# A change to a kernel

A Trainium2 kernel in raw Bass. Each change is traced through the code before it is run; then its result is given, and at the end why.

## The inputs

From the reference program:

~~~python
D_MODEL = 1024
BATCH = 1
SEQ = 256
DEPTH = 2
HEAD_DIM = 64
ATT_HEADS = D_MODEL // 128
ATT_WIDTH = ATT_HEADS * HEAD_DIM
DILATED_CONFIGS = ((128, 1), (512, 4), (2048, 16))
BLOCK = 128
ROPE_THETA = 10000.0
RWKV_HEAD = 64
RWKV_HEADS = D_MODEL // 128
RWKV_WIDTH = RWKV_HEADS * RWKV_HEAD
DECAY_LORA = 64
AAA_LORA = 64
GATE_LORA = 128
RWKV_COLS = 3 * RWKV_WIDTH + DECAY_LORA + AAA_LORA + GATE_LORA
GMLP_CHUNK = 128
GMLP_GROUPS = 8
GMLP_WIDTH = D_MODEL // 2
GMLP_GROUP_DIM = GMLP_WIDTH // GMLP_GROUPS
N_BRANCH = 3
IN_COLS = 3 * ATT_WIDTH + RWKV_COLS + 2 * GMLP_WIDTH + N_BRANCH * D_MODEL
D_FF = 2816
CONV_WIDTH = 3
RMS_EPS = 1e-6
LN_EPS = 1e-5
GN_EPS = 64e-5
N_HEADS = 8
KV_HEADS = 2
GROUP = N_HEADS // KV_HEADS
Q_DIM = N_HEADS * HEAD_DIM
KV_DIM = KV_HEADS * HEAD_DIM
WINDOW = 128
NUM_BUCKETS = 32
MAX_DISTANCE = 128
CONV_DIM = 512
CONV_WIDTH_2 = 31
N_BRANCHES = 2
GATE_DIM = N_BRANCHES * D_MODEL
PLE_DIM = 256
NEG_INF = -1e9
def setup_inputs(seed=0):
    out = dict(first_inputs(seed))
    for name, value in second_inputs(seed + 1).items():
        if name != "x":
            out[name + "_2"] = value
    return out
def setup_inputs(seed=0):
    import zlib
    import numpy as np
    out = dict(_drawn_inputs(seed))
    spreads = {}
    factors = {'norm_mix': 3.244,
     'rwkv_w_up': 8.0,
     'rwkv_a0': 8.0,
     'rwkv_k_k': 6.893,
     'rwkv_k_a': 5.451,
     'rwkv_gn_w': 8.0,
     'rwkv_gn_b': 8.0,
     'gmlp_ln_g': 8.0,
     'gmlp_ln_b': 8.0,
     'gmlp_b_s': 6.561,
     'ffn_conv_b': 8.0,
     'rel_bias_2': 8.0,
     'norm_ffn1_2': 5.476,
     'norm_mix_2': 6.201,
     'q_norm_2': 8.0,
     'k_norm_2': 8.0,
     'sink_2': 8.0,
     'conv_b_2': 12.279,
     'conv_ln_g_2': 20.535,
     'conv_ln_b_2': 20.197,
     'norm_ffn2_2': 6.141,
     'norm_pe_2': 64.0}
    for name, (base, spread) in spreads.items():
        noise = np.random.default_rng([zlib.crc32(name.encode()), seed]).standard_normal(out[name].shape)
        drawn = base * np.exp(spread * noise) if base else spread * noise
        out[name] = __import__('jax').numpy.asarray(drawn.astype(out[name].dtype))
    for name, factor in factors.items():
        out[name] = (out[name] * factor).astype(out[name].dtype)
    return out
~~~

## The kernel

This version passes the check below. Parts that the changes do not touch are left out, as marked.

~~~python
import math
from contextlib import ExitStack
import numpy as np
import concourse.bass as bass
from concourse import mybir
from concourse.alu_op_type import AluOpType as ALU
ACT = mybir.ActivationFunctionType
AX = mybir.AxisListType
F32 = mybir.dt.float32
F32R = mybir.dt.float32r
MUL, ADD, SUB, MAX, MIN = ALU.mult, ALU.add, ALU.subtract, ALU.max, ALU.min
S = 256
D = 1024
KD = 8
FF = 2816
KF = 22
L = 2
BT = 8
FIRST = 16
SUMMED = 5
CW, CV = 31, 20
NT1 = 58 * 8 + 24 * 4 + 64 + 44 * 8 + 22 * 8
NT2 = 2 * (44 * 8 + 22 * 8) + 30 * 8 + 32 + 32 + 64 + 64 + 16
NBLK = L * (NT1 + NT2) // BT
NABLK = L * 48 * 8 // BT
CB = BT * 128
RAW, HL, RAWA = 7, 5, 2
U0 = 16512
KB = 1024
I_RWKV = 1536
I_GMLP = I_RWKV + 1792
I_GATE = I_GMLP + 1024
# ... lines 33 to 38 left out
PARG = [("norm_final", 8), ("c", 8)]
def par_columns():
    at, n = {}, 0
    for l in range(L):
        for name, w in PAR1 + PAR2:
            at[name, l] = (n, w)
            n += w
    for name, w in PARG:
        at[name, 0] = (n, w)
        n += w
    return at, n
PARC, NPAR = par_columns()
CST = [("ident", 128), ("bo", 128), ("bom", 128), ("ones", 128), ("one", 1), ("mhalf", 1), ("eps6", 1), ("eps5", 1),
       ("epsg", 1), ("cos", 256), ("sin", 256),
       ("bias1", 256), ("lvl", 6 * 64), ("mk", 256)]
CSTC = {}
# ... lines 55 to 58 left out
NCST = _n
# ... lines 60 to 106 left out
    def __init__(self, handle, step=1):
        self.handle, self.step, self.n, self.at = handle, step, 0, {}
class Done:
    def __init__(self, instruction, banks):
        self.instruction, self.banks = instruction, banks
    def then_inc(self, sig, *names, frees=None):
        sig.n += sig.step
        for name in names:
            sig.at[name] = sig.n
        if frees is not None:
            self.banks.freed[frees] = (sig, names[0])
        if self.instruction is not None:
            self.instruction.then_inc(sig.handle, sig.step)
class Banks:
    def __init__(self, aps):
        self.aps, self.of, self.freed = aps, {}, {}
        self.restart()
    def restart(self):
        self.last, self.turn = [None] * len(self.aps), {}
    def take(self, pool, use):
        n = self.turn[pool] = (self.turn.get(pool, -1) + 1) % len(pool)
        before, self.last[pool[n]] = self.last[pool[n]], use
        self.of[use] = pool[n]
        return before
    def __call__(self, use):
        return self.aps[self.of[use]]
class Line:
    def __init__(self, e, banks):
        self.e, self.banks, self.seen = e, banks, {}
    def wait_ge(self, sig, name=None):
        if name is None:
            v = sig.n
        else:
            assert self.e is None or name in sig.at, name
            v = sig.at.get(name, 0)
        if v > self.seen.get(id(sig), 0):
            self.seen[id(sig)] = v
            if self.e is not None:
                self.e.wait_ge(sig.handle, v)
    def done(self, f):
        return Done(None if self.e is None else f(self.e), self.banks)
    def dma(self, out, in_):
        return self.done(lambda e: e.dma_start(out, in_))
    def mm(self, out, l, r, start, stop):
        return self.done(lambda e: e.matmul(out, l, r, start=start, stop=stop, skip_group_check=True))
    def tp(self, out, in_, ident):
        n = in_.shape[0]
        return self.done(lambda e: e.transpose(out, in_, ident[0:n, 0:n]))
    def tt(self, out, a, b, op):
        return self.done(lambda e: e.tensor_tensor(out, a, b, op))
    def ts(self, out, a, s1, s2, o0, o1=None):
        if o1 is None:
            return self.done(lambda e: e.tensor_scalar(out, a, s1, None, o0))
        return self.done(lambda e: e.tensor_scalar(out, a, s1, s2, o0, o1))
    def stt(self, out, a, s, b, o0, o1):
        return self.done(lambda e: e.scalar_tensor_tensor(out=out, in0=a, scalar=s, in1=b, op0=o0, op1=o1))
    def copy(self, out, in_):
        return self.done(lambda e: e.tensor_copy(out, in_))
    def recip(self, out, in_):
        return self.done(lambda e: e.reciprocal(out, in_))
    def reduce(self, out, in_, op, negate=False):
        return self.done(lambda e: e.tensor_reduce(out, in_, AX.X, op, negate=negate))
    def scan(self, out, a, b, s, o0, o1):
        return self.done(lambda e: e.tensor_tensor_scan(out, a, b, s, o0, o1))
    def stats(self, out, in_):
        return self.done(lambda e: e.bn_stats(out, in_))
    def aggr(self, out, in_):
        return self.done(lambda e: e.bn_aggr(out, in_))
    def memset(self, out, v):
        return self.done(lambda e: e.memset(out, v))
    def act(self, out, in_, f, bias=None, scale=1.0, acc=None):
        kw = {}
        if bias is not None:
            kw["bias"] = bias
        if acc is not None:
            kw["accum_out"] = acc
        return self.done(lambda e: e.activation(out, in_, f, scale=scale, **kw))
class Flow:
    def __init__(self, at_block, ada):
        self.n, self.at_block, self.sides, self.flags, self.mods = 0, at_block, {}, set(), set()
        self.pause = self.slow = False
        self.ada = ada_order(self, ada)
        self.sides["ada"] = self.ada
    def tick(self):
        for name in reversed(list(self.sides)):
            if next(self.sides[name], "end") == "end":
                del self.sides[name]
    def tiles(self, n):
        for _ in range(n):
            self.n += 1
            if self.n % BT == 0:
                self.at_block(self.n // BT - 1)
                self.tick()
    def chain(self, name, steps, step, first=False):
        g = self.steps(steps, step)
        if first:
            self.sides = {name: g, **self.sides}
        else:
            self.sides[name] = g
    def steps(self, steps, step):
        for s in steps:
            if s == "next":
                yield
            elif s[0] == "until":
                while s[1] not in self.flags:
                    yield
            elif s[0] == "flag":
                self.flags.add(s[1])
            else:
                step(*s)
    def finish(self, name):
        if name in self.sides:
            for _ in self.sides.pop(name):
                pass
    def until(self, flag):
        while flag not in self.flags:
            self.tick()
    def need(self, l, g):
        self.pause = False
        while (l, g) not in self.mods:
            next(self.ada)
# ... lines 228 to 273 left out
def att1_steps(l):
    return [("scores", 0), "next", ("scores", 1), ("flag", ("qk free", l)), ("max", 0), "next", ("exp", 0), ("max", 1), "next",
            ("divide", 0), ("exp", 1), "next", ("divide", 1), "next", "next", ("turn", 0), "next", ("until", ("ys free", l)), ("out", 0),
            ("turn", 1), "next", ("out", 1)]
def att2_steps(l):
    s = ["next", "next"]
    for p in range(2):
        s += [("scores", p), "next", ("max", p)] + [("out", 0)] * p
        s += ["next", ("exp", p), "next", ("divide", p), "next", "next", ("turn", p), "next"]
    return s + [("out", 1)]
# ... lines 284 to 300 left out
LN_STEPS = [("stats",), "next", ("sqrt",), "next", ("recip",), "next", ("norm",)]
# ... lines 302 to 331 left out
ORDER = main_order()
MAIN, WIDE, GEN, ONE, STAT = (0, 1, 3), (0, 1, 4, 5, 6, 7), (4, 5, 6, 7), (2,), (3,)
CONV, ATT2, FIRST_ADA = (4,), (5, 6, 7, 2), (0,)
Z_PAIRS = (6, 2)
def build(nc, T):
    ctx = ExitStack()
    order, aorder = [], []
    with ctx:
        cur = [U0]
        def place(name, cols, dt=F32, at=None, parts=128):
            if at is None:
                at = cur[0]
                cur[0] += -(-cols * 4 // 32) * 32
            return nc.alloc_sbuf_tensor_at(name, [parts, cols], dt, offset=at)
# ... lines 346 to 351 left out
        cst = place("cst", NCST)
        par = place("par", NPAR)
        mod = place("mod", L * 48)
        sml = place("sml", 256)
        rs_t = place("rs_t", 256)[:, :]
        var_t = place("var_t", 256)[:, :]
        acc_t = [place(f"acc{i}", 512)[:, :] for i in range(2)]
        bs = place("bs", 512)[:, :]
        base = cur[0]
        NU = (229344 - base) // KB
        assert NU >= 107, NU
        ar = place("arena", NU * 256)
        def un(a, n):
            return ar[:, a * 256:(a + n) * 256]
        def alias(name, a, n, dt=F32R):
            return place(name, n * 256, dt, at=base + a * KB)
        def t256(ap, k):
            return ap[k] if isinstance(ap, list) else ap[:, k * 256:(k + 1) * 256]
        def t512(ap, k):
            return ap[:, k * 512:(k + 1) * 512]
        def halves(ap, n):
            return [t256(ap, 2 * k) for k in range(n)], [t256(ap, 2 * k + 1) for k in range(n)]
        def C(name):
            a, w = CSTC[name]
            return cst[:, a:a + w]
        def P(name, l=0, j=0, n=1):
            a, w = PARC[name, l]
            return par[:, a + j:a + j + n]
        def bc(ap, n, shape):
            return ap.unsqueeze(n).broadcast_to(shape)
        def two(ap):
            return ap.rearrange("p (j t) -> p j t", j=2)
        def q4(ap):
            return ap.rearrange("p (m t) -> p m t", m=4)
        def q8(ap):
            return ap.rearrange("p (q t) -> p q t", q=8)
        def by_h(ap, h):
            return ap.rearrange("p (h t) -> p h t", h=h)
        bank = [ctx.enter_context(nc.psum_tensor(f"bank{i}", [128, 512], F32)) for i in range(8)]
# ... lines 391 to 393 left out
        def signal(name, step=1):
            signals.append(Signal(ctx.enter_context(nc.semaphore(name)), step))
            return signals[-1]
# ... lines 397 to 399 left out
        pe_cv, v_cv, a_cv = (signal(f"{e}_conv") for e in ("pe", "dve", "act"))
        pe_ad, v_ad = signal("pe_modulation"), signal("dve_modulation")
        v_ln, a_ln, g_ln = (signal(f"{e}_token_norm") for e in ("dve", "act", "pool"))
        d_raw = [signal(f"dma_raw{i}", 16) for i in range(RAW)]
        d_af = [signal(f"dma_first_ada{i}", 16) for i in range(FIRST)]
        d_ada = [signal(f"dma_ada{i}", 16) for i in range(RAWA)]
        d_c, d_par, d_cst0, d_cst, d_x, d_small, d_b2, d_scr, d_hank, d_p, d_pp, d_pq, d_out = (
            signal(f"dma_{n}", 16) for n in ("c", "par", "cst0", "cst", "x", "small", "bias2", "scr", "hank", "p", "p_out",
                                             "p_back", "out"))
        c_at = PARC["c", 0][0]
        cact = sml[:, 0:8]
        negw0, halfa0 = sml[:, 32:40], sml[:, 40:48]
        gsc, ghalf, omu = sml[:, 112:120], sml[:, 136:144], sml[:, 208:222]
        lora, wsT, lnb = un(45, 4), un(53, 4), un(61, 4)
        w3 = by_h(wsT, 8)
# ... lines 415 to 421 left out
        def shift1(l, k):
            return mod[:, l * 48 + k:l * 48 + k + 1]
        def shift2(l, k):
            return mod[:, l * 48 + 24 + k:l * 48 + 25 + k]
        def next_norm(kind, l):
            gfg = sml[:, 184:192]
            if kind == "wout":
                return ("n2", l), None, None, None
# ... lines 430 to 440 left out
        def out_scale(kind, l, m):
            if kind == "wout":
                return ghalf[:, m:m + 1]
            if kind == "down":
                return mod[:, l * 48 + 40 + m:l * 48 + 41 + m]
            return 0.5
# ... lines 447 to 451 left out
        AR = un(29, 8).rearrange("p (q a t) -> p q a t", a=2, t=128)
# ... lines 453 to 458 left out
        mid = q8(Lc)[:, :, 63:64]
        elm, emid, send, nka = sml[:, 64:68], sml[:, 200:208].unsqueeze(2), sml[:, 72:76], sml[:, 193:197]
        NB, NK = by_h(un(65, 8), 8), by_h(un(73, 8), 8)
        Tm, TTm, Ym = by_h(un(89, 2), 8), by_h(un(91, 2), 8), by_h(un(53, 2), 8)
# ... lines 463 to 468 left out
        PT1 = by_h(un(14, 6), 4)
        nm1, rs1 = sml[:, 80:96], sml[:, 96:112]
        Vt1 = un(20, 4)
        u, vtk = un(89, 4), un(93, 4)
        uv = u.rearrange("p (m c i) -> p m c i", m=4, c=2)
        st6, mv, nmv = sml[:, 120:132], sml[:, 132:136], sml[:, 48:50]
        gr = un(0, 8)
        thr = [rs_t, var_t]
# ... lines 477 to 487 left out
        gA, gC = un(73, 8), un(89, 8)
        rcol = sml[:, 176:178]
        S_ = un(28, 8).rearrange("p (s T k) -> p s T k", s=4, T=2)
        S8 = S_.rearrange("p s T k -> p (s T) k")
        PT2 = un(36, 8).rearrange("p (s a t) -> p s a t", s=4, a=2)
        mx2, nm2, rs2, es2 = sml[:, 144:152], sml[:, 152:160], sml[:, 160:168], sml[:, 168:176]
        cacc, cyc, cy2 = un(16, 4), un(20, 4), un(24, 4)
        diag = [un(62, 2)[:, i * 128:(i + 1) * 128] for i in range(4)]
# ... lines 496 to 498 left out
        def v4(ap):
            return ap.rearrange("p (m T) -> p m T", m=4)
        def ada_source(n, w):
            b, j = divmod(n, BT)
            src = ar[:, b * CB:(b + 1) * CB] if b < FIRST else rada[b % RAWA][:, :]
            return b, src[:, j * 128:(j + w) * 128]
        def ada_acc(i, w):
            return un(73 + 2 * i, 2) if i < 3 else acc_t[i % 2]
        def nothing(*_):
            pass
        def tensor_program(e):
            pe = Line(e, ps)
            def take(pool, use):
                before = ps.take(pool, use)
                if before in ps.freed:
                    pe.wait_ge(*ps.freed[before])
                return ps(use)
            def ada(what, i, l, m0, w, k, n):
                g, j0 = divmod(m0, 8)
                use = ("ada", l, g)
                if what == "direct":
# ... lines 520 to 522 left out
                    pe.wait_ge(d_af[b], ("first ada", b))
                    pe.wait_ge(v_ad, "cact")
                    for j in range(w):
                        x = pe.mm(ps(use)[:, 2 * j:2 * j + 1], src[:, j * 128:(j + 1) * 128], cact[:, k:k + 1],
# ... lines 527 to 529 left out
                elif what == "sum":
                    if j0 == 0 or (l, m0) == (0, 8):
                        take(ONE, use)
                    pe.wait_ge(d_cst0, "cst0")
                    pe.wait_ge(v_ad, ("acc", i, 7))
                    for j in range(w):
                        x = pe.mm(ps(use)[:, 2 * (j0 + j):2 * (j0 + j) + 1], ada_acc(i, w)[:, j * 128:(j + 1) * 128], C("one"),
# ... lines 537 to 539 left out
            def tile(keys):
                b, i = divmod(f.n, BT)
                n = len(keys)
                assert i + n <= BT
                if e is None:
                    order.extend(keys)
                pe.wait_ge(v_main, ("lo", b))
                f.n += n
                cols = slice(i * 128, (i + n) * 128)
                return hi[b % HL][:, cols], lo[b % RAW][:, cols], [("block", b)] if i + n == BT else []
            def h_in(norm):
                return (lambda k: t256(hh, k), lambda k: t256(hl, k), lambda k: pe.wait_ge(v_main, ("h", norm, k)))
# ... lines 552 to 564 left out
            def pair(pool, use, name, l, cols, x, nk=KD):
                o = take(pool, use)
                for j, m in enumerate(cols):
                    proj(t256(o, j), name, l, m, x, nk, [use] if j == len(cols) - 1 else [])
# ... lines 569 to 600 left out
            def ffn_in(i, l, ms, turns):
                outs = [(("f", i, l, m, j), j * FF + m * 128) for m in ms for j in range(2)]
                wide(f"w_ffn{i}_in_2", l, hw, outs, turns, ready=lambda k: pe.wait_ge(v_main, ("h", (f"f{i}", l), k)))
# ... lines 604 to 639 left out
            def rwkv(l):
# ... lines 641 to 654 left out
                def blocks(o, left, right):
                    for h in range(8):
                        for s in range(2):
                            rows = slice(64 * s, 64 * s + 64)
                            i = pe.mm(o[rows, h * 64:(h + 1) * 64], left(h, rows), right(h, rows), True, True)
                    return i
                def n_block(h, rows):
                    return NB[rows, h, rows]
                def x(c):
                    VT = tokV[:, c * 512:(c + 1) * 512]
# ... lines 665 to 677 left out
                def step(what, *q):
# ... lines 679 to 767 left out
                    elif what == "y":
                        c = q[0]
                        VT = tokV[:, c * 512:(c + 1) * 512]
# ... lines 771 to 897 left out
            def ys(sig, name, h=ysh, low=ysl):
                return lambda k: t256(h, k), lambda k: t256(low, k), lambda k: pe.wait_ge(sig, name(k))
# ... lines 900 to 916 left out
            def p_proj(l, pairs):
                for m in pairs:
                    pair(GEN if l else WIDE, ("p proj", l, m), "w_pe_proj_2", l, [("c", (2 * m + j) * 128) for j in range(2)],
                         ys(v_main, lambda k: ("p", l), pfh, pfl), 2)
            def flips(pool, heads):
                for h in heads:
                    o = take(pool, ("bias2", h))
                    pe.wait_ge(d_hank, "hank")
                    pe.mm(o, flip, hank[:, h, :, :].rearrange("p T s -> p (T s)"), True, True).then_inc(pe_main, ("bias2", h))
# ... lines 926 to 1095 left out
mw,
# ... lines 1097 to 1106 left out
        def vector_program(e):
            v = Line(e, ps)
            def split(c):
                if 0 <= c < NBLK:
                    v.wait_ge(a_main, ("hi", c))
                    v.tt(lo[c % RAW][:, :], raw[c % RAW][:, :], hi[c % HL][:, :].bitcast(F32), SUB).then_inc(v_main, ("lo", c))
            def ada(what, i, l, m0, w, k, n):
                if what == "acc":
# ... lines 1115 to 1120 left out
                    if k == 0:
                        v.wait_ge(v_ad, "cact")
                        if i >= 5:
                            v.wait_ge(pe_ad, ("sum", i - 2))
                        x = v.ts(acc, src, cact[:, k:k + 1], None, MUL)
                    else:
                        v.wait_ge(v_ad, ("acc", i, k - 1))
                        x = v.stt(acc, src, cact[:, k:k + 1], acc, MUL, ADD)
                    x.then_inc(v_ad, ("acc", i, k), *([("ada done", b)] if (n + w) % BT == 0 else []))
                elif what == "factor":
                    factor(("n1", 0))
                elif what == "mod":
                    g = m0 // 8
                    v.wait_ge(pe_ad, ("sum", i))
                    v.wait_ge(d_par, "par")
                    v.tt(mod[:, l * 48 + 8 * g:l * 48 + 8 * g + 8],
                         ps(("ada", l, g))[:, 0:16].rearrange("p (j t) -> p j t", t=2)[:, :, 0], P("b_ada", l, 8 * g, 8), ADD).then_inc(
                        v_ad, ("mod", l, g), frees=("ada", l, g))
            f = Flow(lambda b: split(b + HL - 1), ada)
            def factor(norm):
                v.wait_ge(a_main, ("sd", norm))
                v.recip(rs_t, var_t).then_inc(v_main, ("rs", norm))
            def half_factor(norm):
                v.wait_ge(v_main, ("rs", norm))
                v.ts(var_t, rs_t, 0.5, None, MUL).then_inc(v_main, ("half rs", norm))
# ... lines 1146 to 1162 left out
            def gain(norm, l, at, name):
                v.stt(gsc, mod[:, l * 48 + at:l * 48 + at + 8], 1.0, P(name, l, 0, 8), ADD, MUL).then_inc(v_main, ("gain", norm))
            def ffn_sums(item):
                for j in range(2):
                    use, dst = (*item, j), t256(ftmp2[item[3] % 4], j)
                    v.wait_ge(a_main, ("share", *use))
                    v.tt(dst, t256(ps(use), 0), dst, ADD).then_inc(v_main, ("sum", *item), frees=use)
# ... lines 1170 to 1184 left out
            def add_square(norm, m):
                v.wait_ge(a_main, ("sq", norm, m))
                if m > 1:
                    v.wait_ge(v_main, ("sq part", norm, m - 1))
                v.tt(t256(sqb, 0), t256(sqb, 0), t256(sqb, m), ADD).then_inc(
                    v_main, ("sq part", norm, m), *([("sq sum", norm)] if m == SUMMED else []))
                if norm == ("f1", 0):
                    if m > 1:
                        v.wait_ge(v_main, ("fsq part", m - 1))
                    v.tt(t256(ht, 0), t256(ht, 0), t256(ht, m), ADD).then_inc(
                        v_main, ("fsq part", m), *(["fsq sum"] if m == SUMMED else []))
            def updates(kind, l, p, nk):
                both = p == 0 and kind in ("wout", "wo")
                for m in (2 * p, 2 * p + 1):
                    use = (kind, l, m)
                    f.tiles(nk if not both else 2 * nk * (1 - m))
                    v.wait_ge(pe_main, use)
                    x_update(kind, l, m, [t256(ps(use), 0), t256(ps(use), 1)], use)
# ... lines 1203 to 1361 left out
                    elif what == "norm":
                        v.wait_ge(d_small, ("small", l))
                        for c in range(2):
                            vv = vtk[:, c * 512:(c + 1) * 512]
                            v.wait_ge(a_ln, ("norm", l, c))
                            v.tt(vv, vv, lnb[:, 0:512], MUL).then_inc(v_ln)
                            v.wait_ge(v_ln)
                            v.tt(vv, vv, lnb[:, 512:1024], ADD).then_inc(v_ln, ("ln", l, c))
                return step
            def attention1(l):
                def step(what, p):
                    s0, s1 = S0b[p], S1b[p]
                    if what == "scores":
                        for name, dst, bias in (("s0", s0, C("bias1")[:, 128:256]), ("s1", s1, C("bias1"))):
                            for g in range(2):
                                use = (name, l, p, g)
                                w = bias.shape[1]
                                v.wait_ge(pe_at, use)
                                v.stt(dst[:, 2 * g:2 * g + 2, :], by_h(ps(use)[:, 0:2 * w], 2), 0.125, bc(bias, 1, [128, 2, w]),
                                      MUL, ADD).then_inc(v_at, use, frees=use)
                    elif what == "max":
                        v.wait_ge(v_at, ("s1", l, p, 1))
                        v.reduce(nm1[:, 4 * p:4 * p + 4], s0, MAX, True).then_inc(v_at, ("max", l, p, 0))
                        v.reduce(nm1[:, 8 + 4 * p:12 + 4 * p], s1, MAX, True).then_inc(v_at, ("max", l, p, 1))
                    elif what == "divide":
                        for c, s, w in ((0, s0, 128), (1, s1, 256)):
                            r = rs1[:, 8 * c + 4 * p:8 * c + 4 * p + 4]
                            v.wait_ge(a_at, ("exp", l, p, c))
                            v.recip(r, r).then_inc(v_at, ("divide", l, p, c))
                            v.wait_ge(v_at, ("divide", l, p, c))
                            v.tt(s, s, r.unsqueeze(2).broadcast_to([128, 4, w]), MUL).then_inc(v_at, ("p", l, p, c))
                    elif what == "out":
                        use = ("att", l, p)
                        sl = slice(p * 512, (p + 1) * 512)
                        v.wait_ge(a_at, use)
                        v.tt(ysl[:, sl], ps(use), ysh[:, sl].bitcast(F32), SUB).then_inc(v_at, use, frees=use)
                return step
            def attention2(l):
                def step(what, p):
                    sk = P("sink_2", l, 4 * p, 4).unsqueeze(2).broadcast_to([128, 4, 2])
                    if what == "scores":
                        for j in range(2):
                            for g in range(2):
                                use = ("s", l, p, g, j)
                                v.wait_ge(pe_at, use)
                                v.wait_ge(a_main, ("bias2", 7))
                                v.stt(S_[:, 2 * g + j, :, :], ps(use).rearrange("p (T k) -> p T k", T=2), 0.125,
                                      bias2[:, 4 * g + 2 * p + j, :, :], MUL, ADD).then_inc(v_at, use, frees=use)
                    elif what == "max":
                        v.wait_ge(v_at, ("s", l, p, 1, 1))
                        v.reduce(mx2.rearrange("p (s T) -> p s T", s=4), S_, MAX).then_inc(v_at)
                        v.wait_ge(v_at)
                        v.tt(v4(mx2), v4(mx2), sk, MAX).then_inc(v_at)
                        v.wait_ge(v_at)
                        v.ts(nm2, mx2, -1.0, None, MUL).then_inc(v_at, ("max2", l, p))
                        v.wait_ge(v_at)
                        v.tt(v4(es2), v4(nm2), sk, ADD).then_inc(v_at, ("sink", l, p))
                    elif what == "divide":
                        v.wait_ge(a_at, ("exp2", l, p))
                        v.tt(rs2, rs2, es2, ADD).then_inc(v_at)
                        v.wait_ge(v_at)
                        v.recip(rs2, rs2).then_inc(v_at, ("divide2", l, p))
                    elif what == "out":
                        use = ("att2", l, p)
                        sl = slice(p * 512, (p + 1) * 512)
                        v.wait_ge(a_at, use)
                        v.tt(ysl[:, sl], ps(use), ysh[:, sl].bitcast(F32), SUB).then_inc(v_at, use, frees=use)
                return step
            def conv2(l):
                def w(m, j):
                    return P("conv_w_2", l, j * 4 + m)
                def step(what, *q):
                    if what == "taps":
                        pr, j0 = q
                        for j in range(j0, min(j0 + 2, CV)):
                            for m in (pr, pr + 1):
                                o = t256(cacc, m)
                                if j == 0:
                                    v.wait_ge(v_main, ("c", l, m))
                                    x = v.ts(o, Cb[:, m, 0:256], w(m, 0), P("conv_b_2", l, m), MUL, ADD)
                                else:
                                    v.wait_ge(v_cv, ("tap", l, m, j - 1))
                                    x = v.stt(o, Cb[:, m, j:j + 256], w(m, j), o, MUL, ADD)
                                x.then_inc(v_cv, ("tap", l, m, j))
                    elif what == "conv sum":
                        pr = q[0]
                        o = cacc[:, pr * 256:(pr + 2) * 256]
                        v.wait_ge(pe_cv, ("tap", l, pr + 1, CW - 1))
                        v.wait_ge(v_cv, ("tap", l, pr + 1, CV - 1))
                        v.tt(o, o, ps(("conv", l, pr)), ADD).then_inc(v_cv, ("conv sum", l, pr), frees=("conv", l, pr))
                        if pr == 2:
                            v.wait_ge(v_cv, ("conv sum", l, 2))
                            v.tt(cy2[:, 0:512], cacc[:, 0:512], cacc[:, 512:1024], ADD).then_inc(v_cv, ("conv half", l))
                            v.wait_ge(v_cv, ("conv half", l))
                            v.tt(cy2[:, 0:256], cy2[:, 0:256], cy2[:, 256:512], ADD).then_inc(v_cv, ("conv total", l))
                    elif what == "mean":
                        v.wait_ge(pe_cv, ("cmean", l))
                        v.stt(q4(cyc), bc(ps(("cmean", l))[:, 0:256], 1, [128, 4, 256]), -2.0, q4(cacc), MUL, ADD).then_inc(
                            v_cv, ("cmean", l), frees=("cmean", l))
                    elif what == "square":
                        v.wait_ge(a_cv, ("csq", l))
                        v.tt(cy2[:, 0:512], cy2[:, 0:512], cy2[:, 512:1024], ADD).then_inc(v_cv, ("csq half", l))
                        v.wait_ge(v_cv, ("csq half", l))
                        v.tt(cy2[:, 0:256], cy2[:, 0:256], cy2[:, 256:512], ADD).then_inc(v_cv, ("csq total", l))
                    elif what == "norm":
                        v.wait_ge(a_cv, ("crs", l))
                        v.tt(q4(cyc), q4(cyc), bc(cacc[:, 0:256], 1, [128, 4, 256]), MUL).then_inc(v_cv, ("cnorm", l))
                    elif what == "split":
                        for half in range(2):
                            sl = slice(half * 512, (half + 1) * 512)
                            v.wait_ge(a_cv, ("split", l, half))
                            v.tt(ycl[:, sl], cy2[:, sl], ych[:, sl].bitcast(F32), SUB).then_inc(v_cv, ("split", l, half))
                return step
            def rope(l, p):
                o, s = qk[:, p * 512:(p + 1) * 512], sw[:, (p % 2) * 512:(p % 2 + 1) * 512]
                v.wait_ge(a_main, ("swap", l, p))
                v.wait_ge(d_cst, "cst")
                v.tt(two(o), two(o), bc(C("cos"), 1, [128, 2, 256]), MUL).then_inc(v_main, ("cos", l, p))
                v.wait_ge(v_main, ("cos", l, p))
                v.wait_ge(g_main, ("sin", l, p))
                v.tt(o, o, s, ADD).then_inc(v_main, ("qk", l, p))
            def p_low(l):
                v.wait_ge(a_main, ("p", l))
                v.tt(pfl[:, :], pf, pfh[:, :].bitcast(F32), SUB).then_inc(v_main, ("p", l))
            def merge(name, l, m, h, low):
                v.wait_ge(a_main, (name, l, m))
                v.tt(t256(low, m), t256(merged, m), t256(h, m).bitcast(F32), SUB).then_inc(
                    v_main, ("h", ("merged", l), m) if name == "m1" else (name, l, m))
            def ffn_halves(nid, m, x):
                v.wait_ge(a_main, ("act", nid, m))
                v.tt(t256(actl, m), x, t256(acth, m).bitcast(F32), SUB).then_inc(v_main, ("act", nid, m))
            v.wait_ge(a_main, "exp c")
            v.ts(sml[:, 8:16], sml[:, 8:16], 1.0, None, ADD).then_inc(v_ad)
            v.wait_ge(v_ad)
            v.recip(sml[:, 16:24], sml[:, 8:16]).then_inc(v_ad)
            v.wait_ge(v_ad)
            v.wait_ge(d_c, "c")
            v.tt(cact, P("c", 0, 0, 8), sml[:, 16:24], MUL).then_inc(v_ad, "cact")
            v.wait_ge(d_par, "par")
            for l in range(L):
                v.ts(negw0[:, 4 * l:4 * l + 4], P("rwkv_w0", l, 0, 4), -1.0, None, MUL).then_inc(v_main)
                v.ts(halfa0[:, 4 * l:4 * l + 4], P("rwkv_a0", l, 0, 4), 0.5, None, MUL).then_inc(v_main, "negated")
            late = None
            for item in ORDER:
                what, q = item[0], item[1:]
                if what in ("flag", "until", "finish", "pause", "slow"):
                    if what == "flag":
                        f.flags.add(q[0])
                    elif what == "until":
                        f.until(q[0])
                    elif what == "finish":
                        f.finish(q[0])
                    elif what == "pause":
                        f.pause = q[0]
                    else:
                        f.slow = q[0]
                elif what == "pause if":
                    f.pause = q[0] in f.mods
                elif what == "need":
                    f.need(*q)
                elif what == "start1":
                    l = q[0]
                    norm = ("n1", l)
                    f.need(l, 0)
                    f.need(l, 1)
                    f.slow = False
                    v.wait_ge(v_ad, ("mod", l, 1))
                    gain(norm, l, 8, "norm_mix")
                    if l:
                        factor(norm)
                    normed(norm, l, shift1, {1: 1, 3: 2, 5: 3} if l == 0 else (), (3, 6) if l else ())
                    v.ts(omu, P("rwkv_mu", l, 0, 14), -1.0, 1.0, MUL, ADD).then_inc(v_main, ("omu", l))
                elif what == "z first":
                    f.tiles(32)
                elif what == "z":
                    l, p = q
                    if p not in Z_PAIRS:
                        f.tiles(16)
                    for j in range(2):
                        m = 2 * p + j
                        o = t256(ps(item), j)
                        v.wait_ge(a_main, ("z", l, 2 * p + 1))
                        v.stt(z[:, m, 1:256], o[:, 0:255], P("rwkv_mu", l, m), z[:, m, 1:256], MUL, ADD).then_inc(
                            v_main, ("z", l, m), frees=item if j else None)
                elif what == "rwkv":
                    f.chain(item, rwkv_steps(q[0]), rwkv(q[0]))
                elif what == "bias table":
                    v.wait_ge(pe_main, item)
                    v.tt(fb[0:8, :], ps(item)[0:8, :], vmask[0:8, :], ADD).then_inc(v_main, item, frees=item)
                elif what in ("gmlp v", "v"):
                    if what == "v":
                        rope(q[0], 3)
                    f.tiles(32)
                    if what == "gmlp v":
                        v.wait_ge(d_small, ("small", q[0]))
                        v.tt(w3, w3, bc(C("mk")[:, 128:256], 1, [128, 8, 128]), MUL).then_inc(v_main, ("mask", q[0]))
                elif what == "token norm":
                    f.chain(item, LN_STEPS + [("flag", ("ln", q[0]))], token_norm(q[0]))
                elif what in ("gmlp u", "gate"):
                    f.tiles(16)
                elif what == "spatial":
                    l = q[0]
                    for c in range(2):
                        v.wait_ge(pe_main, (what, l, c))
                        v.wait_ge(d_small, ("small", l))
                        s = vtk[:, c * 512:(c + 1) * 512]
                        v.tt(s, ps((what, l, c)), bs, ADD).then_inc(v_main, ("spatial sum", l, c), frees=(what, l, c))
                        v.wait_ge(v_main, ("spatial sum", l, c))
                        v.wait_ge(a_main, ("gmlp u", l, 1))
                        v.tt(uv[:, :, c, :], uv[:, :, c, :], q4(s), MUL).then_inc(v_main, (what, l, c))
                elif what == "gmlp y":
                    l = q[0]
                    v.wait_ge(a_main, ("ys2", l))
                    v.tt(ysl[:, :], u, ysh[:, :].bitcast(F32), SUB).then_inc(v_main, ("ys2", l))
                elif what == "qk":
                    l, p = q
                    f.tiles(16)
                    if p:
                        rope(l, p - 1)
                elif what == "attention1":
                    f.chain(("att1", q[0]), att1_steps(q[0]), attention1(q[0]), True)
                elif what == "branch2":
                    l, p = q
                    f.tiles(8)
                    mg = merged[:, p * 512:(p + 1) * 512]
                    v.wait_ge(pe_main, item)
                    v.wait_ge(a_main, ("gate", l, 2, p))
                    v.stt(mg, mg, 1.0, ps(item), ADD, MUL).then_inc(v_main, item, frees=item)
                elif what == "branch0":
                    l, m = q
                    f.tiles(12)
                    th, mg = thr[m % 2], t256(merged, m)
                    v.wait_ge(a_main, item)
                    v.stt(th, th, 1.0, ps(item)[:, 256:512], ADD, MUL).then_inc(v_main, ("b0", l, m), frees=item)
                    v.wait_ge(v_main, ("b0", l, m))
                    v.tt(mg, mg, th, ADD).then_inc(v_main, item)
                elif what == "branch1":
                    l, p = q
                    f.tiles(8)
                    sl = slice(p * 512, (p + 1) * 512)
                    v.wait_ge(pe_main, item)
                    v.wait_ge(a_main, ("gate", l, 1, p))
                    v.stt(gr[:, sl], gr[:, sl], 1.0, ps(item), ADD, MUL).then_inc(v_main, ("b1", l, p), frees=item)
                    v.wait_ge(v_main, ("b1", l, p))
                    v.tt(merged[:, sl], merged[:, sl], gr[:, sl], ADD).then_inc(v_main, item)
                    for m in (2 * p - 2, 2 * p - 1) if p else ():
                        merge("m1", l, m, hh, hl)
                    for m in (6, 7) if p == 3 else ():
                        merge("m1", l, m, hh, hl)
                elif what == "out half":
                    l = q[0]
                    v.wait_ge(v_ad, ("mod", l, 2))
                    v.ts(ghalf, mod[:, l * 48 + 16:l * 48 + 24], 0.5, None, MUL).then_inc(v_main, ("ghalf", l))
                    v.wait_ge(v_main, ("ghalf", l))
                elif what == "wout":
                    if q == (0, 1):
                        p_low(0)
                    updates(what, q[0], q[1], KD)
                elif what == "norm2":
                    l = q[0]
                    v.wait_ge(v_ad, ("mod", l, 4))
                    gain(("n2", l), l, 32, "norm_ffn")
                    factor(("n2", l))
                    normed(("n2", l), l, shift2, (), () if l else (3, 6))
                elif what in ("up first", "f first"):
                    f.tiles(32)
                    late = later = None
                    if what == "f first":
                        norm = (f"f{q[0]}", q[1])
                        for m in range(2):
                            ffn_sums(("f", *q, m))
                        factor(norm)
                        if norm == ("f1", 0):
                            v.wait_ge(v_main, ("rs", norm))
                            v.tt(var_t, rs_t, rs_t, MUL).then_inc(v_main)
                            v.wait_ge(v_main)
                            v.wait_ge(pe_main, ("stat2", 7))
                            v.tt(var_t, var_t, adab[:, 256:512], MUL).then_inc(v_main, "final var", frees="stat2")
# ... lines 1640 to 1659 left out
                        def w(j):
                            return P("ffn_conv_w", l, j * KF + m)
# ... lines 1662 to 1671 left out
                elif what == "down":
                    l, p = q
                    if p == 0:
                        v.wait_ge(v_ad, ("mod", l, 5))
                    if p == 0 and l == 1:
                        v.tt(sml[:, 184:192], P("norm_final", 0, 0, 8), P("norm_ffn1_2", 0, 0, 8), MUL).then_inc(v_main, "gfg")
                        v.wait_ge(v_main, "gfg")
                    if (l, p) == (0, 1):
# ... lines 1680 to 1796 left out
        def scalar_program(e):
            a = Line(e, ps)
            def split(b):
                if b < NBLK:
                    a.wait_ge(d_raw[b % RAW], ("raw", b))
                    if b >= HL:
                        a.wait_ge(pe_main, ("block", b - HL))
                    a.act(hi[b % HL][:, :], raw[b % RAW][:, :], ACT.Copy).then_inc(a_main, ("hi", b))
            f = Flow(lambda b: split(b + HL), nothing)
            def square(norm, m):
                if norm:
                    a.act(t256(sqb, m), t256(xT, m), ACT.Square).then_inc(a_main, ("sq", norm, m))
            def deviation(norm):
                a.wait_ge(pe_main, ("stat", norm, 7))
                a.act(var_t, statb[:, 0:256], ACT.Sqrt, bias=C("eps6")).then_inc(a_main, ("sd", norm), frees=("stat", norm))
            def normed(norm, l, shift, splits=(), beside=()):
                for k in range(8):
                    a.wait_ge(v_main, ("hx", norm, k))
                    a.act(t256(hh, k), t256(ht, k), ACT.Identity, bias=shift(l, k)).then_inc(a_main, ("h", norm, k))
                    if k in splits:
                        split(splits[k])
                    if k in beside:
                        f.tiles(8)
            def p_proj(l):
                for m in range(4):
                    use = ("p proj", l, m)
                    a.wait_ge(pe_main, use)
                    a.act(t512(pp[l], m), ps(use), ACT.Copy).then_inc(a_main, use, frees=use)
            def flips(heads):
                for h in heads:
                    a.wait_ge(pe_main, ("bias2", h))
                    a.act(bias2[:, h, :, :].rearrange("p T s -> p (T s)"), ps(("bias2", h)), ACT.Copy).then_inc(
                        a_main, ("bias2", h), frees=("bias2", h))
            def p_high(l):
                a.wait_ge(d_p, ("p", l))
                if l:
                    a.wait_ge(pe_main, ("p proj", 0, 3))
                a.act(pfh[:, :], pf, ACT.Copy).then_inc(a_main, ("p", l))
            def x_update(kind, l, m):
                norm, g, h, _ = next_norm(kind, l)
                a.wait_ge(v_main, ("x", norm, m))
                if g:
                    a.act(t256(h, m), t256(xT, m), ACT.Identity, scale=g(m)).then_inc(a_main, ("h", norm, m))
                if norm == ("f1", 0):
                    a.act(t256(ht, m), t256(xT, m), ACT.Square, scale=P("norm_final", 0, m)).then_inc(a_main, ("fsq", m))
                square(norm, m)
            def updates(kind, l, p, nk):
                if p == 0:
                    a.act(sml[:, 192:193], C("one"), ACT.Sqrt).then_inc(a_main)
                both = p == 0 and kind in ("wout", "wo")
                for m in (2 * p, 2 * p + 1):
                    f.tiles(nk if not both else 2 * nk * (1 - m))
                    x_update(kind, l, m)
# ... lines 1850 to 1963 left out
            def token_norm(l):
                var = mv[:, 1:4:2]
                def step(what):
                    if what == "sqrt":
                        a.wait_ge(v_ln, ("aggr", l, 1))
                        a.act(var, var, ACT.Sqrt, bias=C("eps5")).then_inc(a_ln, ("sqrt", l))
                    elif what == "norm":
                        a.wait_ge(v_ln, ("offset", l))
                        for c in range(2):
                            vv = vtk[:, c * 512:(c + 1) * 512]
                            a.act(vv, vv, ACT.Identity, bias=nmv[:, c:c + 1], scale=var[:, c:c + 1]).then_inc(a_ln, ("norm", l, c))
                return step
# ... lines 1976 to 2053 left out
            def merge(name, l, m, h):
                a.act(t256(h, m), t256(merged, m), ACT.Copy).then_inc(a_main, (name, l, m))
            def ffn_shares(item):
                i, l, m = item[1:]
                if m >= 4:
                    a.wait_ge(v_main, ("act", (f"f{i}", l), m - 4))
                for j in range(2):
                    use = (*item, j)
                    a.wait_ge(pe_main, use)
                    a.act(t256(ftmp2[m % 4], j), t256(ps(use), 1), ACT.Copy).then_inc(a_main, ("share", *use))
            def ffn_halves(nid, m, x, sig_name):
                a.wait_ge(v_main, sig_name)
                a.act(t256(acth, m), x, ACT.Copy).then_inc(a_main, ("act", nid, m))
            a.dma(par[:, c_at:c_at + 8], T["par"][:, c_at:c_at + 8]).then_inc(d_c, "c")
            a.dma(par[:, 0:c_at], T["par"][:, 0:c_at]).then_inc(d_par, "par")
            a.wait_ge(d_c, "c")
            a.act(sml[:, 8:16], P("c", 0, 0, 8), ACT.Exp, scale=-1.0).then_inc(a_main, "exp c")
            a.wait_ge(d_x, "x")
            for m in range(8):
# ... lines 2073 to 2075 left out
            for item in ORDER:
# ... lines 2077 to 2092 left out
                elif what == "start1":
# ... lines 2094 to 2103 left out
                    else:
                        deviation(norm)
                    a.wait_ge(v_ad, ("mod", l, 0))
                    normed(norm, l, shift1, {1: 2, 3: 3, 5: 4} if l == 0 else (), (3, 6) if l else ())
                    if l:
# ... lines 2109 to 2193 left out
                elif what == "norm2":
                    l = q[0]
                    deviation(("n2", l))
                    a.wait_ge(v_ad, ("mod", l, 3))
                    normed(("n2", l), l, shift2, (), () if l else (3, 6))
                    if l == 0:
# ... lines 2200 to 2414 left out
        def sync_program(e):
            s = Line(e, ps)
            def load(b):
                if b < NBLK:
                    if b >= RAW:
                        s.wait_ge(pe_main, ("block", b - RAW))
                    s.dma(raw[b % RAW][:, :], T["W"][b]).then_inc(d_raw[b % RAW], ("raw", b))
            def load_ada(b):
                if b < NABLK:
                    if b >= FIRST + RAWA:
                        s.wait_ge(v_ad, ("ada done", b - RAWA))
                    s.dma(rada[b % RAWA][:, :], T["WA"][b]).then_inc(d_ada[b % RAWA], ("ada", b))
            def ada(what, i, l, m0, w, k, n):
                b = n // BT
                if what in ("acc", "direct"):
                    if e is None:
                        aorder.extend(("w_ada", l, k, m0 + j) for j in range(w))
                    if b >= FIRST and (n + w) % BT == 0:
                        load_ada(b + RAWA)
# ... lines 2434 to 2450 left out
            for item in ORDER:
# ... lines 2452 to 2467 left out
                elif what == "start1":
# ... lines 2469 to 2472 left out
                    if l == 0:
                        s.wait_ge(v_ad, ("acc", 2, 7))
                        s.wait_ge(pe_ad, "direct")
                    else:
# ... lines 2477 to 2592 left out
def features_first(x):
    n = x.shape[1] // 128
    return np.ascontiguousarray(np.asarray(x).T.reshape(n, 128, x.shape[0]).transpose(1, 0, 2).reshape(128, -1))
def program(nc):
    def din(name, shape):
        return nc.dram_tensor(name, list(shape), F32, kind="ExternalInput").ap()
    T = dict(W=din("W", (NBLK, 128, CB)), WA=din("WA", (NABLK, 128, CB)), par=din("par", (128, NPAR)),
# ... lines 2600 to 2603 left out
    T["out"] = nc.dram_tensor("out", [128, 2048], F32, kind="ExternalOutput").ap()
    scr = nc.dram_tensor("scr", [8, 512], F32, kind="Internal").ap()
    T["scr"] = scr
    T["pp"] = nc.dram_tensor("p_projected", [L, 128, 2048], F32, kind="Internal").ap()
    T["hank"] = [bass.AP(scr.tensor, 128 * (1 - t), [[1, 128], [512, 8], [1, 256]]) for t in range(2)]
    return build(nc, T)
def kernel(**inputs):
# ... lines 2611 to 2621 left out
    arrays = dict(
        W=stream(inputs, order, NBLK), WA=stream(inputs, aorder, NABLK), par=packed_parameters(inputs),
# ... lines 2624 to 2631 left out
~~~

## The check

Each version is built for the chip and then run in the instruction-level simulator with its race detector on. The run must end, and the outputs must be finite and agree with the reference within bounds. A version can fail by a data race, a semaphore race, a deadlock, NaN or inf, wrong values, a read of memory that it has not written, or a refusal by the build. The simulator fills memory that was never written with NaN and refuses most reads of bytes that still belong to an earlier tile.

## Change 1, to the kernel above

~~~diff
--- before.py
+++ after.py
@@ -1494,6 +1494,7 @@
             v.ts(sml[:, 8:16], sml[:, 8:16], 1.0, None, ADD).then_inc(v_ad)
             v.wait_ge(v_ad)
             v.recip(sml[:, 16:24], sml[:, 8:16]).then_inc(v_ad)
+            v.done(lambda e: e.tensor_tensor_reduce(acc_t[0], acc_t[0], acc_t[1], 1.0, sml[:, 253:254], MUL, ADD, sml[:, 252:253])).then_inc(v_ad)
             v.wait_ge(v_ad)
             v.wait_ge(d_c, "c")
             v.tt(cact, P("c", 0, 0, 8), sml[:, 16:24], MUL).then_inc(v_ad, "cact")
~~~

### Trace

1. There is one hunk, in `vector_program` after the SiLU reciprocal. It adds `e.tensor_tensor_reduce(acc_t[0], acc_t[0], acc_t[1], 1.0, sml[:, 253:254], MUL, ADD, sml[:, 252:253])` with `.then_inc(v_ad)`. It touches `acc_t[0]` and `acc_t[1]` ([128, 512] fp32 each), columns 252 and 253 of `sml`, and the semaphore `v_ad`. There is no PSUM bank, pool, DMA or loop index in it.

2. Placement. `acc_t = [place(f"acc{i}", 512)[:, :] for i in range(2)]` is taken between `var_t` and `bs`, at `cur[0]`, which advances by 2048 bytes per partition for each. `base = cur[0]` comes after that, so no arena alias made by `alias` (at `base + a * KB`) covers either buffer. `sml` is [128, 256], so 252:253 and 253:254 are in bounds. No placement grows.

3. Semaphore arithmetic. Before the hunk the prologue raises `v_ad` to 1 (`v.ts`) and 2 (`v.recip`), and `v.wait_ge(v_ad)` waits for `sig.n` = 2. With the hunk `sig.n` is 3 when that wait is formed, so it waits for 3 and still covers the reciprocal. "cact" becomes 4. Do other engines see a stale count? Named waits such as `pe.wait_ge(v_ad, "cact")` look up `sig.at`, which `then_inc` fills with the new total. Every increment of `v_ad` shown is issued by VectorE, so the shift by one is uniform. That question closes with `sig.at[name] = sig.n`.

4. Neighbour hazards. The new instruction sits behind `v.recip(sml[:, 16:24], sml[:, 8:16])` with no wait between, but its `sml` columns are 252 and 253, disjoint from 8:24. The next instruction, `v.tt(cact, ...)`, writes `sml[:, 0:8]` after the wait for 3. Later accumulators may write `acc_t`, but `ada` starts them after `v.wait_ge(v_ad, "cact")`, which is 4 and lies behind the new instruction. No overlap is left unordered on this engine.

5. Operand rules. All operands lie in SBUF, are fp32 and start at partition 0, so the two tensor inputs share a quadrant and the hang rule of the VectorE page does not apply. Output equals input 0 elementwise with the same pattern. The `Line` wrappers show no `tensor_tensor_reduce`. Whether the builder and the compiler back end accept this form is not settled by the Trainium skill; it remains a possible refusal, with no printed line for it.

6. Who writes the inputs? The first write of `acc_t` by VectorE is in `ada`, through `ada_acc(i, w)`: `return un(73 + 2 * i, 2) if i < 3 else acc_t[i % 2]`. For i = 0, 1, 2 it is arena space. For i = 3 it is `acc_t[1]`, for i = 4 it is `acc_t[0]`, for i = 5 `acc_t[1]` again. Each starts at k = 0 with `v.ts(acc, src, cact[:, k:k + 1], None, MUL)`, which needs `cact`, computed after the new line. So neither buffer has its first accumulator write before the read.

7. Could another engine fill them first? Before the new line VectorE waits only for `v.wait_ge(a_main, "exp c")` and for its own `v_ad`. On ScalarE, "exp c" comes from the activation into `sml[:, 8:16]`, preceded in that prologue by the two `par` loads and a wait on `d_c`. None of that writes `acc_t`. The pool and sync programs are partly left out, but even a write there would have no ordering wait in front of this read.

8. `sml[:, 253:254]`, the scalar operand, has no writer in the printed prologue either. The named slices shown stop at 208:222 (`omu`). Column 252 is only the reduction output.

9. Effect of the result. The product goes to `acc_t[0]` and the sum to column 252. For i = 4, k = 0 overwrites `acc_t[0]` with a `ts` that does not read `acc`, so the garbage would not reach the output. That shields the final numbers, but not the read itself: 512 elements of each buffer per partition are fetched while still holding the never-written fill.

10. Weighing. Semaphores, bounds and same-engine order hold. The certain fault, on every schedule, is the read of `acc_t[0]`, `acc_t[1]` and `sml[:, 253:254]` before any writer. A refusal of the instruction at build is the alternative that would come earlier. The forecast is a failure on reading memory that was never written.

Verdict before the run: it reads memory that it has not written, or goes out of bounds (chance of passing: 4 in 100).

### Result

The version read memory that it had not written, or went out of bounds.

~~~text
RuntimeError: Attempt to read data for sbuf tensor acc0_78 (id: 35) accessed memory that's uninitialized
~~~

## Trying a fix

Step 6 found it: `acc0` in the message is `acc_t[0]`, placed as `acc{i}` with i = 0 and first read by the added line; 78 and 35 are tool labels. Step 8's scalar column 253 shares the slip, as does `acc_t[1]`, so all three need ordered first writes.

~~~diff
--- before.py
+++ after.py
@@ -1495,4 +1495,8 @@
             v.wait_ge(v_ad)
             v.recip(sml[:, 16:24], sml[:, 8:16]).then_inc(v_ad)
+            v.memset(acc_t[0], 0.0).then_inc(v_ad)
+            v.memset(acc_t[1], 0.0).then_inc(v_ad)
+            v.memset(sml[:, 253:254], 0.0).then_inc(v_ad)
+            v.wait_ge(v_ad)
             v.done(lambda e: e.tensor_tensor_reduce(acc_t[0], acc_t[0], acc_t[1], 1.0, sml[:, 253:254], MUL, ADD, sml[:, 252:253])).then_inc(v_ad)
             v.wait_ge(v_ad)
~~~

The three memsets write every element that the reduction reads, and the wait for 5 orders them before it. The reduction raises `v_ad` to 6 and "cact" becomes 7; named waits follow through `sig.at`. No space is added. The remaining risks are a left-out early user of `acc_t` or of columns 252 and 253, and a fault in the reduction that the first read hid. Both look unlikely. Chance of passing: 85 in 100.

The patched version passed the check.

The run confirms that the three memsets and the wait for 5 close the read of unwritten memory, and that no second fault in the reduction was behind it; the patched version was not run on a chip. The patch cures the fault and drops no line of the change, though the reduction now works on zeros. The memset of column 253 and that of `acc_t[1]` were not tested alone. No other printed place needs mending.

## Why change 1 failed

The deciding rule comes from the check: memory never written holds NaN, and a VectorE read of it, like this one, is refused even where the result is unused. Before the change, each VectorE accumulator in `ada` was first written at k = 0 by a `ts` that does not read it, and each later `stt` waited for `("acc", i, k - 1)`.

On a chip, likely only scratch would be spoiled: the printed k = 0 `ts` overwrites `acc_t[0]` without reading it, `cact` does not depend on the product, and no printed line reads column 252. This was not run, and parts of the program are left out.

The trace in hindsight. The forecast was right, and by the real cause. Step 6 decided it, and its ordering holds. The counts of step 3 hold too. The result settles step 5's doubt about a refusal by the build, since the version reached a read of memory, and the patched version passed with the same instruction. The message confirms only the first buffer; the same fault in `acc_t[1]` and `sml[:, 253:254]` follows from the code and was not reported. Step 9's claim that the garbage stays out of the output rests partly on left-out lines.

To carry over. When an added instruction reads a scratch buffer in a prologue, find that buffer's first writer and the signal it waits for. If the signal is raised after the new read on the same engine, the buffer is still unwritten, even where the result is never used.
